# A change to a kernel

A Trainium2 kernel in Tile for eight cores. Each change is traced through the code before it is run; then its result is given, and at the end why.

## The inputs

From the reference program:

~~~python
D_MODEL = 1024
BATCH = 1
SEQ = 512
DEPTH = 2
MEM_LEN = 256
GRID_W = 64
Q_BLOCK = 128
EPS = 1e-6
ATTN_HEADS = 8
ATTN_KV_HEADS = 2
HEAD_DIM = 64
ATTN_Q_W = ATTN_HEADS * HEAD_DIM
ATTN_KV_W = ATTN_KV_HEADS * HEAD_DIM
ROPE_THETA = 10000.0
GMLP_W = 512
GMLP_GROUPS = 4
GMLP_GROUP_W = GMLP_W // GMLP_GROUPS
GMLP_CHUNK = 128
LRU_W = 512
LRU_HEADS = 8
LRU_HEAD_W = LRU_W // LRU_HEADS
CONV_W = 4
LRU_C = 8.0
N_DIR = 2
N_BRANCH = 3
XATTN_HEADS = 4
XATTN_HEAD_DIM = D_MODEL // XATTN_HEADS
D_FF = 2816
MIX_IN_W = ATTN_Q_W + 2 * ATTN_KV_W + 2 * GMLP_W + 2 * LRU_W + N_BRANCH * D_MODEL
MIX_IN_SPLITS = (
    ATTN_Q_W,
    ATTN_Q_W + ATTN_KV_W,
    ATTN_Q_W + 2 * ATTN_KV_W,
    ATTN_Q_W + 2 * ATTN_KV_W + GMLP_W,
    ATTN_Q_W + 2 * ATTN_KV_W + 2 * GMLP_W,
    ATTN_Q_W + 2 * ATTN_KV_W + 2 * GMLP_W + LRU_W,
    ATTN_Q_W + 2 * ATTN_KV_W + 2 * GMLP_W + 2 * LRU_W,
)
kernel_name = "hybrid_gated_parallel_encoder"
_first_inputs = setup_float32
~~~

The reference program's inputs, by name, type and shape, before any split over the cores:

~~~text
x: bfloat16 [1, 512, 1024]
mem: bfloat16 [1, 256, 1024]
ffn1_norm: bfloat16 [2, 1024]
ffn1_w_in: bfloat16 [2, 1024, 5632]
ffn1_w_out: bfloat16 [2, 2816, 1024]
mix_norm: bfloat16 [2, 1024]
w_mix_in: bfloat16 [2, 1024, 5888]
b_gate: bfloat16 [2, 3072]
q_norm: bfloat16 [2, 64]
k_norm: bfloat16 [2, 64]
attn_up: bfloat16 [2, 512, 1024]
gmlp_v_norm: bfloat16 [2, 512]
gmlp_ws: bfloat16 [2, 4, 128, 128]
gmlp_bs: bfloat16 [2, 4, 128]
gmlp_up: bfloat16 [2, 512, 1024]
lru_conv_w: bfloat16 [2, 4, 512]
lru_conv_b: bfloat16 [2, 512]
lru_wa: bfloat16 [2, 2, 8, 64, 64]
lru_ba: bfloat16 [2, 2, 512]
lru_wi: bfloat16 [2, 2, 8, 64, 64]
lru_bi: bfloat16 [2, 2, 512]
lru_lambda: bfloat16 [2, 2, 512]
lru_up: bfloat16 [2, 512, 1024]
w_mix_out: bfloat16 [2, 1024, 1024]
xattn_norm: bfloat16 [2, 1024]
mem_norm: bfloat16 [2, 1024]
xattn_wq: bfloat16 [2, 1024, 1024]
xattn_wkv: bfloat16 [2, 1024, 2048]
xattn_wo: bfloat16 [2, 1024, 1024]
ffn2_norm: bfloat16 [2, 1024]
ffn2_w_in: bfloat16 [2, 1024, 5632]
ffn2_w_out: bfloat16 [2, 2816, 1024]
final_norm: bfloat16 [1024]
~~~

## The kernel

This version passes the check below. Parts that the changes do not touch are left out, as marked.

~~~python
import numpy as np
from concourse import bass, mybir
BF = mybir.dt.bfloat16
F16 = mybir.dt.float16
F32 = mybir.dt.float32
U16 = mybir.dt.uint16
ACT = mybir.ActivationFunctionType
ALU = mybir.AluOpType
AX = mybir.AxisListType
CORES = ("core_a", "core_b", "hbm")
QUADS = ("core_a", "core_b")
L = 2
T = 512
HT = 256
NH = 2
D = 1024
KD = 8
FH = 352
FM = (128, 128, 96)
MEM = 256
EPS = 1e-6
GC1 = 0.7978845608028654
GC2 = 0.7978845608028654 * 0.044715
DMA_DEPTH = 3
# ... lines 25 to 51 left out
def _rope_tables():
    rows = T // 64
    row = np.repeat(np.arange(rows), 64).astype(np.float32)
    col = np.tile(np.arange(64), rows).astype(np.float32)
    inv = (10000.0 ** (-np.arange(16, dtype=np.float32) / 16)).astype(np.float32)
    ar = row[:, None] * inv[None, :]
    ac = col[:, None] * inv[None, :]
    c = np.concatenate([np.cos(ar), np.cos(ar), np.cos(ac), np.cos(ac)], axis=1)
    s = np.concatenate([-np.sin(ar), np.sin(ar), -np.sin(ac), np.sin(ac)], axis=1)
    return np.stack([c, s], axis=1).astype(np.float32)
class _Kernel:
    def __init__(self, tc, ins, out):
        self.tc, self.nc, self.ins, self.out = tc, tc.nc, ins, out
        self.wq = []
        self.todo = []
        self.gate = None
    def later(self, n):
        return self.tc.high_priority(offset=-n)
    def wload(self, out, in_):
        ins = self.nc.sync.dma_start(out=out, in_=in_)
        if len(self.wq) >= DMA_DEPTH:
            self.tc.add_manual_dep(
                ins.ins,
                self.wq[-DMA_DEPTH].ins.name,
                mybir.DependencyInfo(mybir.DependencyClass.Sync, mybir.DependencyReason.DATA),
                reason="pace",
            )
        if self.gate is not None:
            self.tc.add_manual_dep(
                ins.ins,
                self.gate.ins.name,
                mybir.DependencyInfo(mybir.DependencyClass.Sync, mybir.DependencyReason.DATA),
                reason="behind the send",
            )
            self.gate = None
        self.wq.append(ins)
        return ins
    def setup(self):
        nc, ins, cp = self.nc, self.ins, self.cp
        self.xin = cp.tile([128, 4, 128], BF, name="xin")
        nc.sync.dma_start(out=self.xin[:], in_=ins["x"][0].rearrange("(t p) f -> p t f", p=128))
        rows0 = cp.tile([2, 128], BF, name="rows0")
        nc.scalar.dma_start(out=rows0[:], in_=ins["ffn1_norm"][:, :])
        self.psp = nc.sync.partition_id()
        idf = cp.tile([128, 128], F32, name="idf")
        self.ident = cp.tile([128, 128], BF, name="ident")
        nc.vector.memset(idf[:], 1.0)
        nc.gpsimd.affine_select(
            out=idf[:], in_=idf[:], pattern=[[-1, 128]], base=0, channel_multiplier=1,
            compare_op=ALU.is_equal, fill=0.0,
        )
        nc.vector.tensor_copy(self.ident[:], idf[:])
        self.ident16 = cp.tile([128, 128], F16, name="ident16")
        nc.vector.tensor_copy(self.ident16[:], idf[:])
        self.ones = cp.tile([128, 1], BF, name="ones")
        nc.vector.memset(self.ones[:], 1.0 / (1024.0 * 256.0))
        self.mhalf = cp.tile([128, 8], F32, name="mhalf")
        nc.vector.memset(self.mhalf[:], -0.5)
        ps = self.pt.tile([128, 2], BF, name="ps_rows0", tag="sm")
        nc.tensor.transpose(ps[:], rows0[:], self.ident[0:2, 0:2])
        self.par0 = cp.tile([128, 2], F32, name="par0")
        nc.vector.tensor_scalar(out=self.par0[:], in0=ps[:], scalar1=1.0 / 16, scalar2=None, op0=ALU.mult)
        self.xres = [cp.tile([128, HT], F32, name=f"xres{h}") for h in range(NH)]
        for h in range(NH):
            px = self.pt.tile([128, 2, 128], BF, name="ps_x", tag="sm")
            for t in range(2):
                nc.tensor.transpose(px[:, t], self.xin[:, 2 * h + t], self.ident[:])
            nc.scalar.copy(self.xres[h][:], px[:].rearrange("p t f -> p (t f)"))
    def pcol(self, key, i=0):
        if key == "ffn1_norm":
            return self.par0[:, i : i + 1]
        c = self.prow[key] + i
        return self.par[:, c : c + 1]
    def param_loads(self):
        nc, ins, cp = self.nc, self.ins, self.cp
        rows = cp.tile([64, 128], BF, name="rows")
        self.rows = rows
        nc.vector.memset(rows[:], 0.0)
        r = {}
        n = 0
        def put(key, cnt, src, cols=slice(0, 128), eng=None):
            nonlocal n
            if key not in r:
                r[key] = n
                n += cnt
            (eng or nc.scalar).dma_start(out=rows[r[key] : r[key] + cnt, cols], in_=src)
        for k in ("mix_norm", "xattn_norm", "ffn2_norm"):
            put(k, 2, ins[k][:, :])
        put("final_norm", 1, ins["final_norm"][:].unsqueeze(0))
        bg = ins["b_gate"]
        put(
            "bg", 6, bg[:, :].rearrange("l (b n) -> (l b) n", b=3)[:, bass.ds(self.psp * 128, 128)], eng=nc.sync
        )
        lo, hi = slice(0, 64), slice(64, 128)
        put("mem_norm", 16, ins["mem_norm"][:, :].rearrange("l (k p) -> (l k) p", p=128))
        cw = ins["lru_conv_w"][:, :, :].rearrange("l k c -> (l k) c")
        put("conv_w", 8, cw, lo)
        put("conv_w", 8, cw, hi)
        put("conv_b", 2, ins["lru_conv_b"][:, :], lo)
        put("conv_b", 2, ins["lru_conv_b"][:, :], hi)
        for key, nm in (("ba", "lru_ba"), ("bi", "lru_bi"), ("lam", "lru_lambda")):
            put(key, 2, ins[nm][:, :, :].rearrange("l d c -> l (d c)"))
        put("gvn", 2, ins["gmlp_v_norm"][:, :], lo)
        assert n <= 64
        self.prow = r
        rope = nc.inline_tensor(_rope_tables(), name="rope_tab")
        self.rt = self.wk.tile([128, 4, 2, 64], F32, name="rt", tag="lru_a", bufs=1)
        nc.scalar.dma_start(out=self.rt[:], in_=rope[:, :, :].rearrange("(t p) c f -> p t c f", p=128))
        self.qg = cp.tile([128, 2, L, 64], BF, name="qg")
        for i, k in enumerate(("q_norm", "k_norm")):
            nc.scalar.dma_start(
                out=self.qg[:, i].rearrange("p l f -> p (l f)"),
                in_=ins[k][:, :].rearrange("l f -> (l f)").partition_broadcast(128),
            )
        self.wst = cp.tile([128, L, 2, 64], BF, name="wst")
        for i, k in enumerate(("lru_wa", "lru_wi")):
            nc.scalar.dma_start(out=self.wst[:, :, i], in_=ins[k][:, :, 0].rearrange("l d i o -> (d i) l o"))
        self.wsr = cp.tile([128, L, 128], BF, name="wsr")
        nc.scalar.dma_start(out=self.wsr[:], in_=ins["gmlp_ws"][:, 0].rearrange("l p q -> p l q"))
        self.bsr = cp.tile([64, L, 128], BF, name="bsr")
        nc.scalar.dma_start(
            out=self.bsr[:].rearrange("p l q -> p (l q)"),
            in_=ins["gmlp_bs"][:, 0, :].rearrange("l q -> (l q)").partition_broadcast(64),
        )
        self.bsb = [self.bsr[:, l] for l in range(L)]
    def param_cols(self):
        nc, cp = self.nc, self.cp
        ps = self.pt.tile([128, 64], BF, name="ps_rows", tag="sm")
        nc.tensor.transpose(ps[:], self.rows[:], self.ident[0:64, 0:64])
        self.par = cp.tile([128, 64], F32, name="par")
        nc.vector.tensor_copy(self.par[:], ps[:])
        nc.vector.tensor_scalar(out=self.par[:, 0:7], in0=self.par[:, 0:7], scalar1=1.0 / 16, scalar2=None, op0=ALU.mult)
        self.hpar = cp.tile([128, 64], F32, name="hpar")
        nc.vector.tensor_scalar(out=self.hpar[:], in0=self.par[:], scalar1=0.5, scalar2=None, op0=ALU.mult)
    def param_prep(self):
        nc, cp = self.nc, self.cp
        par, rt = self.par, self.rt
        nc.vector.tensor_scalar(out=self.qg[:, 0], in0=self.qg[:, 0], scalar1=0.125, scalar2=None, op0=ALU.mult)
        qs = cp.tile([128, 2, L, 64], BF, name="qgs")
# ... lines 191 to 195 left out
        for l in range(L):
            gc = cp.tile([128, 4, 2, 64], F32, name=f"gc{l}")
            gs = cp.tile([128, 4, 2, 64], F32, name=f"gs{l}")
# ... lines 199 to 205 left out
        self.sp4 = cp.tile([128, 2], F32, name="sp4")
        self.msp4 = cp.tile([128, 2], F32, name="msp4")
        c = self.prow["lam"]
        lam = par[:, c : c + 2]
        ab = cp.tile([128, 2], F32, name="lam_abs")
# ... lines 211 to 213 left out
        mx = cp.tile([128, 2], F32, name="lam_mx")
# ... lines 215 to 218 left out
        pw = cp.tile([128, L, 5], F32, name="convp")
        nc.vector.memset(pw[:], 0.0)
        self.dg = []
        for l in range(L):
# ... lines 223 to 226 left out
            dg = cp.tile([128, 5, 128], F16, name=f"convd{l}")
# ... lines 228 to 230 left out
        wb = cp.tile([128, L, 2, 128], BF, name="wab")
# ... lines 232 to 237 left out
        for l in range(L):
            pw = self.pt.tile([128, 128], BF, name="ps_ws", tag="sm")
            nc.tensor.transpose(pw[:], self.wsr[:, l], self.ident[:])
            wt = cp.tile([128, 128], BF, name=f"wsT{l}")
            nc.scalar.copy(wt[:], pw[:])
            self.wsT.append(wt)
        self.qT = cp.tile([128, T], F16, name="qT")
        self.kT = cp.tile([128, T], F16, name="kT")
        nc.gpsimd.memset(self.qT[:], 0.0)
        nc.gpsimd.memset(self.kT[:], 0.0)
        self.vaug = cp.tile([128, 4, 72], F16, name="vaug")
        nc.gpsimd.memset(self.vaug[:], 0.5)
        self.vn = cp.tile([128, 4, 128], F16, name="vn")
        nc.gpsimd.memset(self.vn[:], 0.0)
        self.lxp = cp.tile([128, T + 4], F16, name="lxp")
        nc.gpsimd.memset(self.lxp[:], 0.0)
    def mem_load(self):
        self.mem = self.wk.tile([128, 2, D], BF, name="mem", tag="outt", bufs=1)
        self.wload(self.mem[:], self.ins["mem"][0].rearrange("(t p) f -> p t f", p=128))
    def mem_prep(self):
        nc, cp, wk, mem = self.nc, self.cp, self.wk, self.mem
        ss = cp.tile([128, 2], F32, name="mem_ss")
        sc = wk.tile([128, D], BF, name="mem_sq", tag="t4", bufs=1)
        for t in range(2):
            nc.scalar.activation(sc[:], mem[:, t], ACT.Square, accum_out=ss[:, t : t + 1])
        nc.vector.tensor_scalar(out=ss[:], in0=ss[:], scalar1=1.0 / D, scalar2=EPS, op0=ALU.mult, op1=ALU.add)
        rs = cp.tile([128, 2], F32, name="mem_rs")
        nc.gpsimd.tensor_tensor(rs[:], ss[:], self.mhalf[:, 0:2], op=ALU.pow)
        memn = wk.tile([128, 2, D], F16, name="memn", tag="part")
        for t in range(2):
            nc.vector.tensor_scalar(out=memn[:, t], in0=mem[:, t], scalar1=rs[:, t : t + 1], scalar2=None, op0=ALU.mult)
        self.memT = cp.tile([128, KD, MEM], F16, name="memT")
        for k in range(0, KD, 2):
            pm = self.pt.tile([128, 2, 2, 128], F16, name="ps_mem", tag="sm")
            for j in range(2):
                for t in range(2):
                    nc.tensor.transpose(pm[:, j, t], memn[:, t, 128 * (k + j) : 128 * (k + j) + 128], self.ident16[:])
            nc.scalar.copy(self.memT[:, k : k + 2], pm[:].rearrange("p j t f -> p j (t f)"))
    def plan(self, us, fn):
        self.todo.append((us, fn))
    def pump(self, us):
        gate = self.cc.last_trigger if self.nsem else None
        while us > 0 and self.todo:
            t, fn = self.todo.pop(0)
            us -= t
            self.gate, gate = gate, None
            fn()
    def load_ffn(self, l, which):
        ins, wp = self.ins, self.wp
        wi = ins[f"ffn{which}_w_in"]
        wo = ins[f"ffn{which}_w_out"]
        src = wi[l].rearrange("(k p) n -> p k n", p=128)
        w = []
        def part(k, j):
            if not w:
                w.append(wp.tile([128, KD, 2, FH], BF, name="win", tag="win", bufs=2))
                w.append(wp.tile([128, 3, D], BF, name="wout", tag="wout", bufs=2))
            self.wload(w[0][:, k : k + 4, j], src[:, k : k + 4, bass.ds(self.psp * FH + j * 2816, FH)])
        for k in range(0, KD, 4):
            for j in range(2):
                self.plan(1.1, lambda k=k, j=j: part(k, j))
        self.plan(1.5, lambda: self.wload(w[1][:, 0:2], wo[l, 0:256].rearrange("(k p) n -> p k n", p=128)))
        self.plan(0.6, lambda: self.wload(w[1][0:96, 2], wo[l, 256:352]))
        return w
    def load_mix(self, l):
        ins, wp = self.ins, self.wp
        src = ins["w_mix_in"][l].rearrange("(k p) n -> p k n", p=128)
        w = {}
        def head():
            p = self.psp
            wf = w["f"] = wp.tile([128, KD, 256], BF, name="wfeat", tag="wfeat")
            wt = w["t"] = wp.tile([128, KD, 256], BF, name="wtok", tag="wtok")
            kv = (p // 4) * 64
            self.wload(wf[:, :, 128:192], src[:, :, bass.ds(p * 64 + 1792, 64)])
            for i, o in enumerate((p * 64, kv + 512, kv + 640, p * 64 + 1280)):
                self.wload(wt[:, :, 64 * i : 64 * i + 64], src[:, :, bass.ds(o, 64)])
            for i, o in enumerate((768, 2304)):
                self.wload(wf[:, :, 64 * i : 64 * i + 64], src[:, :, bass.ds(p * 64 + o, 64)])
            self.nc.gpsimd.tensor_copy(wf[:, :, 192:256], wf[:, :, 128:192])
        def gate(b):
            if "g" not in w:
                w["g"] = wp.tile([128, KD, 3, 128], BF, name="wgate", tag="wgate")
            self.wload(w["g"][:, :, b], src[:, :, bass.ds(self.psp * 128 + 2816 + b * D, 128)])
        def up(b, nm):
            if "u" not in w:
                w["u"] = wp.tile([128, 3, 4, 128], BF, name="wup", tag="wup")
            s = ins[nm][l].rearrange("(r j p) n -> j r p n", r=8, j=4, p=16)
            for j in range(4):
                self.wload(w["u"][:, b, j], s[j])
        def out():
            w["o"] = wp.tile([128, KD, 128], BF, name="wmo", tag="wmo")
            self.wload(w["o"][:], ins["w_mix_out"][l].rearrange("(k p) n -> p k n", p=128))
        self.plan(6.0, head)
        for b in range(3):
            self.plan(1.5, lambda b=b: gate(b))
        for b, nm in ((1, "gmlp_up"), (0, "attn_up"), (2, "lru_up")):
            self.plan(1.5, lambda b=b, nm=nm: up(b, nm))
        self.plan(1.5, out)
        return w
    def load_kv(self, l):
        w = []
        def part(j):
            src = self.ins["xattn_wkv"][l].rearrange("(k p) n -> p k n", p=128)
            if not w:
                w.append(self.wp.tile([128, KD, 2, 256], BF, name="wkv", tag="wkv"))
            self.wload(w[0][:, :, j], src[:, :, bass.ds((self.psp // 2) * 256 + j * D, 256)])
        for j in range(2):
            self.plan(1.5, lambda j=j: part(j))
        return w
    def load_xattn(self, l):
        ins, wp = self.ins, self.wp
        w = {}
        def q():
            w["q"] = wp.tile([128, KD, 256], BF, name="wxq", tag="wxq")
            self.wload(w["q"][:], ins["xattn_wq"][l].rearrange("(k p) n -> p k n", p=128))
        def o():
            w["o"] = wp.tile([128, KD, 128], BF, name="wxo", tag="wxo")
            self.wload(w["o"][:], ins["xattn_wo"][l].rearrange("(k p) n -> p k n", p=128))
        self.plan(1.5, q)
        self.plan(1.5, o)
        return w
    def send(self, dst, src, **pattern):
        cc = self.cc
        sem = cc.sems[self.nsem]
        self.nsem += 1
        inc = cc.remote_dma_broadcast_einops(dst, src, remote_sem=sem, **pattern)
        cc.wait_inc(sem, inc or 16, acquire=[dst])
    def send_x(self, h, gkey, gi, final=False):
        nc = self.nc
        xr = self.xres[h]
        sq = self.wk.tile([128, HT], BF, name="sq", tag="sq")
        nc.scalar.activation(sq[:], xr[:], ACT.Square)
        pay = self.wk.tile([128, HT + 4], F16, name="xpay", tag="xpay")
        g = self.pcol(gkey, gi)
        pss = self.pt.tile([128, 2], F32, name="ps_ss", tag="sm")
        for t in range(2):
            nc.tensor.matmul(pss[:, t : t + 1], lhsT=sq[:, 128 * t : 128 * t + 128], rhs=self.ones[:], start=True, stop=True)
        if final:
            xg = self.wk.tile([128, HT], F16, name="xg", tag="xg")
            nc.vector.tensor_scalar(out=xg[:], in0=xr[:], scalar1=g, scalar2=None, op0=ALU.mult)
            pf = self.pt.tile([128, 2, 128], F16, name="ps_f", tag="sm")
            for t in range(2):
                nc.tensor.transpose(pf[:, t], xg[:, 128 * t : 128 * t + 128], self.ident16[:])
            nc.vector.tensor_copy(pay[:, 0:HT], pf[:].rearrange("p t f -> p (t f)"))
        else:
            nc.vector.tensor_scalar(out=pay[:, 0:HT], in0=xr[:], scalar1=g, scalar2=None, op0=ALU.mult)
        nc.vector.tensor_copy(pay[:, HT : HT + 4].bitcast(F32), pss[:])
        self.send(self.xall[h][:].bitcast(U16), pay[:].bitcast(U16), repeat="R p f -> S p R f")
    def rstd(self, h):
        nc = self.nc
        xa = self.xall[h]
        tot = self.wk.tile([128, 2], F32, name="tot", tag="tot")
        nc.vector.reduce_sum(tot[:], xa[:, :, HT : HT + 4].bitcast(F32).rearrange("p r t -> p t r"), axis=AX.X)
        nc.vector.tensor_scalar(out=tot[:], in0=tot[:], scalar1=EPS / 256, scalar2=None, op0=ALU.add)
        rs = self.wk.tile([128, 2], F32, name="rs", tag="rs", bufs=4)
        nc.gpsimd.tensor_tensor(rs[:], tot[:], self.mhalf[:, 0:2], op=ALU.pow)
        return rs
    def rstd_bc(self, rs):
        nc = self.nc
        r16 = self.wk.tile([128, 2], F16, name="rs16", tag="rs16")
        nc.vector.tensor_copy(r16[:], rs[:])
        pr = self.pt.tile([128, HT], F32, name="ps_r", tag="sm")
        for t in range(2):
            nc.tensor.matmul(
                pr[:, 128 * t : 128 * t + 128], lhsT=r16[:, t : t + 1].to_broadcast([128, 128]), rhs=self.ident[:],
                start=True, stop=True,
            )
        rb = self.wk.tile([128, HT], F32, name="rb", tag="rb", bufs=3)
        nc.scalar.copy(rb[:], pr[:])
        return rb
    def xk(self, h, k, sl=slice(0, HT)):
        return self.xall[h][:, k, sl]
    def ffn(self, h, w):
        nc, wk = self.nc, self.wk
        win, wout = w
        rb = self.rstd_bc(self.rstd(h))
        hid = self.wk.tile([128, 3, HT], F16, name="hid", tag="hid")
        for i, m in enumerate(FM):
            p = self.pm.tile([128, 2, HT], F32, name="ps_ffn", tag="mm")
            for j in range(2):
                for k in range(KD):
                    nc.tensor.matmul(
                        p[0:m, j], lhsT=win[:, k, j, 128 * i : 128 * i + m], rhs=self.xk(h, k), start=(k == 0), stop=(k == KD - 1)
                    )
            v = wk.tile([128, 2, HT], F16, name="ffn_v", tag="ffn_v")
            nc.vector.tensor_tensor(v[0:m], p[0:m], rb[0:m].unsqueeze(1).to_broadcast([m, 2, HT]), op=ALU.mult)
            th = wk.tile([128, HT], F32, name="ffn_th", tag="ffn_th")
            nc.scalar.activation(th[0:m], v[0:m, 0], ACT.Tanh, scale=0.5)
            t = wk.tile([128, HT], F16, name="ffn_t", tag="ffn_t")
            nc.vector.scalar_tensor_tensor(t[0:m], in0=th[0:m], scalar=1.0, in1=v[0:m, 0], op0=ALU.add, op1=ALU.mult)
            nc.vector.tensor_tensor(hid[0:m, i], t[0:m], v[0:m, 1], op=ALU.mult)
        part = self.wk.tile([128, 8, HT], F16, name="part", tag="part")
        for s in range(0, 8, 2):
            p = self.pm.tile([128, 2, HT], F32, name="ps_out", tag="mm")
            for j in range(2):
                for i, m in enumerate(FM):
                    nc.tensor.matmul(
                        p[:, j], lhsT=wout[0:m, i, 128 * (s + j) : 128 * (s + j) + 128], rhs=hid[0:m, i],
                        start=(i == 0), stop=(i == 2),
                    )
            nc.scalar.copy(part[:, s : s + 2], p[:])
        self.send(self.a2a[h][:], part[:], rearrange="R p S f -> S p R f")
    def ffn_reduce(self, h):
        nc = self.nc
        p = self.pt.tile([128, HT], F32, name="ps_red", tag="sm")
        for r in range(8):
            nc.tensor.matmul(p[:], lhsT=self.ident16[:], rhs=self.a2a[h][:, r], start=(r == 0), stop=(r == 7))
        nc.vector.scalar_tensor_tensor(self.xres[h][:], in0=p[:], scalar=0.25, in1=self.xres[h][:], op0=ALU.mult, op1=ALU.add)
    def gelu2(self, out, src, shape, tag):
        nc, wk = self.nc, self.wk
        a = wk.tile([128] + shape, F32, name="g_a", tag="g_a" + tag)
        nc.scalar.activation(a[:], src, ACT.Square)
        nc.vector.tensor_scalar(out=a[:], in0=a[:], scalar1=GC2, scalar2=GC1, op0=ALU.mult, op1=ALU.add)
        nc.vector.tensor_tensor(a[:], a[:], src, op=ALU.mult)
        nc.scalar.activation(a[:], a[:], ACT.Tanh)
        nc.vector.scalar_tensor_tensor(out, in0=a[:], scalar=1.0, in1=src, op0=ALU.add, op1=ALU.mult)
    def mix_in(self, l, h, w):
        nc, wk = self.nc, self.wk
        wt, wf = w["t"], w["f"]
        rs = self.rstd(h)
        rb = self.rstd_bc(rs)
        self.rbm[h] = rb
        pl = self.pm.tile([128, HT], F32, name="ps_lx", tag="mm")
        for k in range(KD):
            nc.tensor.matmul(pl[:], lhsT=wf[:, k, 128:256], rhs=self.xk(h, k), start=(k == 0), stop=(k == KD - 1))
        nc.vector.tensor_tensor(self.lxp[0:64, 2 + HT * h : 2 + HT * h + HT], pl[0:64], rb[0:64], op=ALU.mult)
        o = 2 + T - HT * (h + 1)
        nc.vector.tensor_tensor(self.lxp[64:128, o : o + HT][:, ::-1], pl[64:128], rb[64:128], op=ALU.mult)
        p = self.pm.tile([128, 2, 256], F32, name="ps_tok", tag="mm")
        for t in range(2):
# ... lines 468 to 471 left out
        pg = self.pm.tile([128, HT], F32, name="ps_gu", tag="mm")
        for k in range(KD):
            nc.tensor.matmul(pg[:], lhsT=wf[:, k, 0:128], rhs=self.xk(h, k), start=(k == 0), stop=(k == KD - 1))
        tk = wk.tile([128, 2, 256], F32, name="tok", tag="tok")
# ... lines 476 to 479 left out
        sq = wk.tile([128, 2, 2, 64], F32, name="qk_sq", tag="qk_sq", bufs=1)
        nc.scalar.activation(sq[:], qk_in, ACT.Square)
        rq0 = wk.tile([128, 4], F32, name="qk_rs", tag="qk_rs")
        nc.vector.reduce_sum(rq0[:], sq[:].rearrange("p t c f -> p (t c) f"), axis=AX.X)
        nc.vector.tensor_scalar(out=rq0[:], in0=rq0[:], scalar1=1.0 / 64, scalar2=EPS, op0=ALU.mult, op1=ALU.add)
        rq = wk.tile([128, 2, 2], F32, name="qk_rq", tag="qk_rq")
        nc.gpsimd.tensor_tensor(rq[:].rearrange("p t c -> p (t c)"), rq0[:], self.mhalf[:, 0:4], op=ALU.pow)
        nc.scalar.copy(self.vaug[:, tt, 0:64], tk[:, :, 128:192])
        b = wk.tile([128, 2, 2, 64], F32, name="qk_b", tag="qk_b")
# ... lines 489 to 493 left out
        t1 = wk.tile([128, 2, 2, 64], F32, name="qk_t1", tag="qk_t1")
        nc.vector.tensor_tensor(t1[:], qk_in, self.GC[l][:, tt], op=ALU.mult)
        nc.vector.tensor_tensor(t1[:], t1[:], b[:], op=ALU.add)
        qk = wk.tile([128, 2, 128], F16, name="qk_o", tag="qk_o")
# ... lines 498 to 500 left out
        pq = self.pt.tile([128, 2, 128], F16, name="ps_qT", tag="sm")
# ... lines 502 to 506 left out
        g2 = wk.tile([128, 2, 64], F32, name="gv2", tag="gv2")
        self.gelu2(g2[:], tk[:, :, 192:256], [2, 64], "v")
        gsq = wk.tile([128, 2, 64], F32, name="gv_sq", tag="gv_sq")
        nc.vector.tensor_tensor(gsq[:], g2[:], g2[:], op=ALU.mult)
        gss = wk.tile([128, 2], F32, name="gv_ss", tag="gv_ss")
        nc.vector.reduce_sum(gss[:], gsq[:], axis=AX.X)
        self.send(self.gall[h][:], gss[:], repeat="R p f -> S p R f")
        self.g2v[h] = g2
        gs = wk.tile([128, HT], F32, name="gu_s", tag="gu_s", bufs=1)
        nc.vector.tensor_tensor(gs[:], pg[:], rb[:], op=ALU.mult)
        g2u = wk.tile([128, HT], F16, name="g2u", tag="g2u")
        self.gelu2(g2u[:], gs[:], [HT], "u")
        self.g2u[h] = g2u
    def gmlp(self, l, h):
        nc, wk = self.nc, self.wk
        tot = wk.tile([128, 2], F32, name="gtot", tag="gtot")
        nc.vector.reduce_sum(tot[:], self.gall[h][:].rearrange("p r t -> p t r"), axis=AX.X)
        nc.vector.tensor_scalar(out=tot[:], in0=tot[:], scalar1=1.0 / 2048, scalar2=EPS, op0=ALU.mult, op1=ALU.add)
        rv = wk.tile([128, 2], F32, name="grv", tag="grv")
        nc.gpsimd.tensor_tensor(rv[:], tot[:], self.mhalf[:, 0:2], op=ALU.pow)
        ps = self.pt.tile([128, 2, 128], F32, name="ps_sv", tag="sm")
# ... lines 528 to 533 left out
        sv = wk.tile([64, 2, 128], F16, name="gsv", tag="gsv")
# ... lines 535 to 539 left out
        pay = wk.tile([64, HT], F16, name="gpay", tag="gpay")
        nc.vector.tensor_tensor(pay[:], sv[:].rearrange("p t f -> p (t f)"), self.g2u[h][0:64], op=ALU.mult)
        self.send(self.br[1][h][:], pay[:], repeat="R (j p) f -> S (R p) j f", sizes={"p": 16, "j": 4})
    def attn(self, l, h):
        nc, wk = self.nc, self.wk
        pT2 = self.pt.tile([64, 2, 128], F16, name="ps_oT", tag="sm")
        for t in range(2):
            qb = 2 * h + t
            qs = self.qT[:, 128 * qb : 128 * qb + 128]
            p1 = self.pm.tile([128, T], F32, name="ps_s1", tag="mm")
            nc.tensor.matmul(p1[:], lhsT=qs, rhs=self.kT[:], start=True, stop=True)
            nm = wk.tile([128, 1], BF, name="nm", tag="nm")
            nc.vector.reduce_max(nm[:], p1[:], axis=AX.X, negate=True)
            p2 = self.pm.tile([128, 4, 128], F32, name="ps_s2", tag="mm")
# ... lines 554 to 556 left out
            pT = wk.tile([128, 4, 128], F16, name="pT", tag="pT")
            nc.scalar.activation(pT[:], p2[:], ACT.Exp)
            po = self.pt.tile([128, 72], F32, name="ps_o", tag="sm")
            for kb in range(4):
                nc.tensor.matmul(po[:], lhsT=pT[:, kb], rhs=self.vaug[:, kb], start=(kb == 0), stop=(kb == 3))
            rc = wk.tile([128, 1], F32, name="att_rc", tag="att_rc")
            nc.vector.reciprocal(rc[:], po[:, 64:65])
            on = wk.tile([128, 64], F16, name="att_o", tag="att_o")
            nc.vector.tensor_scalar(out=on[:], in0=po[:, 0:64], scalar1=rc[:], scalar2=None, op0=ALU.mult)
            nc.tensor.transpose(pT2[:, t], on[:], self.ident16[:])
        pay = wk.tile([64, HT], F16, name="apay", tag="apay")
        nc.scalar.copy(pay[:], pT2[:].rearrange("p t f -> p (t f)"))
        self.send(self.br[0][h][:], pay[:], repeat="R (j p) f -> S (R p) j f", sizes={"p": 16, "j": 4})
    def lru(self, l):
        nc, wk = self.nc, self.wk
        px = self.pm.tile([128, T], F32, name="ps_cv", tag="mm")
        for j in range(5):
            nc.tensor.matmul(px[:], lhsT=self.dg[l][:, j], rhs=self.lxp[:, j : j + T], start=(j == 0), stop=(j == 4))
        xc = wk.tile([128, T], F16, name="xc", tag="xcb", bufs=1)
        nc.scalar.activation(xc[:], px[:], ACT.Identity, bias=self.pcol("conv_b", l))
        th = []
        for i, key in enumerate(("ba", "bi")):
            p = self.pm.tile([128, T], F32, name="ps_ri", tag="mm")
            nc.tensor.matmul(p[:], lhsT=self.wab[l][:, i], rhs=xc[:], start=True, stop=True)
            t = wk.tile([128, T], F32, name=f"th{key}", tag="th" + key, bufs=1)
# ... lines 582 to 586 left out
        a = wk.tile([128, T], F32, name="lru_a", tag="lru_a", bufs=1)
        nc.scalar.activation(a[:], thr[:], ACT.Exp, scale=msp, bias=msp)
        nc.scalar.activation(thr[:], thr[:], ACT.Tanh, scale=sp, bias=sp)
        u = wk.tile([128, T], F32, name="lru_u", tag="lru_u", bufs=1)
# ... lines 591 to 595 left out
        hh = wk.tile([128, T], F32, name="lru_h", tag="thba", bufs=1)
# ... lines 597 to 599 left out
        for h in range(NH):
            hs = slice(HT * h, HT * h + HT)
            o = T - HT * (h + 1)
            s = wk.tile([128, HT], F16, name="lru_s", tag="lru_s", bufs=1)
            nc.vector.tensor_tensor(s[hi], hh[lo, hs], hh[hi, o : o + HT][:, ::-1], op=ALU.add)
            pay = wk.tile([128, HT], F16, name="lpay", tag="lpay")
            nc.vector.tensor_tensor(pay[hi], s[hi], self.g2u[h][hi], op=ALU.mult)
            self.lpay.append(pay)
    def lru_send(self, h):
        self.send(self.br[2][h][:], self.lpay[h][64:128], repeat="R (j p) f -> S (R p) j f", sizes={"p": 16, "j": 4})
    def gates(self, l, h, w):
        nc, wk = self.nc, self.wk
        wg = w["g"]
        gt = wk.tile([128, 3, HT], F16, name="gt", tag="gt")
        c = self.prow["bg"] + 3 * l
        for b in range(3):
            p = self.pm.tile([128, HT], F32, name="ps_g", tag="mm")
            for k in range(KD):
                nc.tensor.matmul(p[:], lhsT=wg[:, k, b], rhs=self.xk(h, k), start=(k == 0), stop=(k == KD - 1))
            nc.vector.tensor_tensor(gt[:, b], p[:], self.rbm[h][:], op=ALU.mult)
            nc.scalar.activation(gt[:, b], gt[:, b], ACT.Tanh, scale=0.5, bias=self.hpar[:, c + b : c + b + 1])
        self.gt[h] = gt
    def merge(self, l, h, w):
        nc, wk = self.nc, self.wk
        up = w["u"]
        m = wk.tile([128, 3, HT], F16, name="mg", tag="mg", bufs=1)
        for b in (1, 0, 2):
            p = self.pm.tile([128, HT], F32, name="ps_up", tag="mm")
# ... lines 628 to 631 left out
        pay = wk.tile([128, HT], F16, name="mpay", tag="mpay")
        nc.vector.tensor_tensor(pay[:], m[:, 0], m[:, 2], op=ALU.add)
        self.send(self.mall[h][:], pay[:], repeat="R p f -> S p R f")
    def mix_out(self, l, h, w):
        nc, wm = self.nc, w["o"]
        p = self.pm.tile([128, HT], F32, name="ps_mo", tag="mm")
        for k in range(KD):
            nc.tensor.matmul(p[:], lhsT=wm[:, k], rhs=self.mall[h][:, k], start=(k == 0), stop=(k == KD - 1))
        nc.vector.scalar_tensor_tensor(self.xres[h][:], in0=p[:], scalar=0.25, in1=self.xres[h][:], op0=ALU.mult, op1=ALU.add)
    def xattn_kv(self, l, w):
        nc, wk = self.nc, self.wk
        (wkv,) = w
        mg = wk.tile([128, KD, MEM], F16, name="memg", tag="outt", bufs=1)
        for k in range(KD):
            nc.vector.tensor_scalar(out=mg[:, k], in0=self.memT[:, k], scalar1=self.pcol("mem_norm", KD * l + k), scalar2=None, op0=ALU.mult)
        pk = self.pm.tile([128, 2, MEM], F32, name="ps_xk", tag="mm")
        for m in range(2):
            for k in range(KD):
                nc.tensor.matmul(pk[:, m], lhsT=wkv[:, k, 0, 128 * m : 128 * m + 128], rhs=mg[:, k], start=(k == 0), stop=(k == KD - 1))
        xk = wk.tile([128, 2, MEM], F16, name="xk", tag="xk")
        nc.scalar.copy(xk[:], pk[:])
        pv = self.pm.tile([128, 2, 256], F32, name="ps_xv", tag="mm")
        for m in range(2):
            for k in range(KD):
                nc.tensor.matmul(pv[:, m], lhsT=mg[:, k, 128 * m : 128 * m + 128], rhs=wkv[:, k, 1], start=(k == 0), stop=(k == KD - 1))
        xv = wk.tile([128, 2, 256], F16, name="xv", tag="xv")
        nc.scalar.copy(xv[:], pv[:])
        self.xkv[l] = (xk, xv)
    def xattn(self, l, h, w):
        nc, wk = self.nc, self.wk
        wq = w["q"]
        xk, xv = self.xkv[l]
        rs = self.rstd(h)
        off = self.voff
        hq = wk.tile([128, KD, 128], F16, name="hq", tag="hq")
        for k in range(0, KD, 4):
            nc.vector.tensor_copy(hq[:, k : k + 4], self.xall[h][:, k : k + 4, bass.ds(off, 128)])
        sc = wk.tile([128, 1], F32, name="xsc", tag="xsc")
        nc.vector.tensor_scalar(out=sc[:], in0=rs[:, bass.ds(self.vpar, 1)], scalar1=1.0 / 16, scalar2=None, op0=ALU.mult)
        pq = self.pm.tile([128, 2, 128], F32, name="ps_xq", tag="mm")
        for m in range(2):
            for k in range(KD):
                nc.tensor.matmul(pq[:, m], lhsT=wq[:, k, 128 * m : 128 * m + 128], rhs=hq[:, k], start=(k == 0), stop=(k == KD - 1))
        q = wk.tile([128, 2, 128], F16, name="xq", tag="xq")
        nc.scalar.copy(q[:], pq[:])
        ps = self.pm.tile([128, MEM], F32, name="ps_xs", tag="mm")
        for m in range(2):
            nc.tensor.matmul(ps[:], lhsT=q[:, m], rhs=xk[:, m], start=(m == 0), stop=(m == 1))
        nm = wk.tile([128, 2], F32, name="xnm", tag="xnm")
        nc.vector.reduce_max(nm[:, 0:1], ps[:], axis=AX.X, negate=True)
        nc.vector.tensor_tensor(nm[:, 0:1], nm[:, 0:1], sc[:], op=ALU.mult)
        P = wk.tile([128, MEM], F16, name="xP", tag="xP")
        sm = wk.tile([128, 1], F32, name="xsm", tag="xsm")
        nc.scalar.activation(P[:], ps[:], ACT.Exp, scale=sc[:], bias=nm[:, 0:1], accum_out=sm[:])
        nc.vector.reciprocal(sm[:], sm[:])
        nc.vector.tensor_scalar(out=P[:], in0=P[:], scalar1=sm[:], scalar2=None, op0=ALU.mult)
        pp = self.pt.tile([128, 2, 128], F16, name="ps_xT", tag="sm")
        for m in range(2):
            nc.tensor.transpose(pp[:, m], P[:, 128 * m : 128 * m + 128], self.ident16[:])
        PT = wk.tile([128, 2, 128], F16, name="xPT", tag="xPT")
        nc.vector.tensor_copy(PT[:], pp[:])
        po = self.pt.tile([128, 2, 128], F32, name="ps_xo", tag="sm")
        for d in range(2):
            for m in range(2):
                nc.tensor.matmul(po[:, d], lhsT=xv[:, m, 128 * d : 128 * d + 128], rhs=PT[:, m], start=(m == 0), stop=(m == 1))
        pay = wk.tile([128, 2, 128], F16, name="xopay", tag="xopay")
        nc.scalar.copy(pay[:], po[:])
        self.send(
            self.a2a[h][:], pay[:].rearrange("p d f -> p (d f)"), repeat="R p f -> S p R f"
        )
    def xattn_out(self, l, h, w):
        nc = self.nc
        wo = w["o"]
        p = self.pm.tile([128, 2, 128], F32, name="ps_xwo", tag="mm")
        for k in range(KD):
            hd, d = k // 2, k % 2
            nc.tensor.matmul(p[:], lhsT=wo[:, k], rhs=self.oall[h][:, 2 * hd : 2 * hd + 2, d], start=(k == 0), stop=(k == KD - 1))
        nc.vector.tensor_tensor(self.xres[h][:], self.xres[h][:], p[:].rearrange("p s f -> p (s f)"), op=ALU.add)
    def finish(self, h):
        nc = self.nc
        rs = self.rstd(h)
        o = self.wk.tile([128, 2, 8, 128], BF, name="outt", tag="outt", bufs=1)
        for t in range(2):
            nc.vector.tensor_scalar(
                out=o[:, t], in0=self.xall[h][:, :, 128 * t : 128 * t + 128], scalar1=rs[:, t : t + 1], scalar2=None, op0=ALU.mult
            )
            r0 = HT * h + 128 * t
            nc.sync.dma_start(out=self.out[0, r0 : r0 + 128, :], in_=o[:, t].rearrange("p r f -> p (r f)"))
    def run(self):
# ... lines 721 to 727 left out
        ):
            self.cp, self.wp, self.wk, self.pm, self.pt = cp, wp, wk, pm, pt
            two = range(NH)
            self.xall = [cp.tile([128, 8, HT + 4], F16, name=f"xall{h}") for h in two]
            self.a2a = [cp.tile([128, 8, HT], F16, name=f"a2a{h}") for h in two]
            self.mall = self.a2a
            self.oall = [t[:].rearrange("p r (d f) -> p r d f", d=2) for t in self.a2a]
            self.gall = [cp.tile([128, 8, 2], F32, name=f"gall{h}") for h in two]
            self.br = [[cp.tile([128, 4, HT], F16, name=f"br{b}_{h}") for h in two] for b in range(3)]
            shared = [t[:] for t in (*self.xall, *self.a2a, *self.gall)]
            shared += [t[:] for b in self.br for t in b]
            self.rbm, self.g2v, self.g2u, self.gt, self.xkv = [None] * 2, [None] * 2, [None] * 2, [None] * 2, [None] * 2
            self.nsem = 0
            with tc.collective(replica_groups=[list(range(8))], shared_outs=shared, sems=52) as cc:
                self.cc = cc
                self.body()
    def body(self):
        nc = self.nc
        two = range(NH)
# ... lines 747 to 751 left out
        self.plan(1.5, self.mem_load)
        w_kv = self.load_kv(0)
        w_mix = self.load_mix(0)
        w_x = self.load_xattn(0)
        w_f2 = self.load_ffn(0, 2)
        self.pump(5.5)
        for h in two:
            self.send_x(h, "ffn1_norm", 0)
        self.param_loads()
        self.pump(13)
        self.param_cols()
        for l in range(L):
            more = l + 1 < L
            self.ffn(0, w_f1)
            self.pump(4)
            if l == 0:
                self.mem_prep()
                self.xattn_kv(0, w_kv)
                self.param_prep()
            self.ffn(1, w_f1)
            self.pump(4)
            for h in two:
                self.ffn_reduce(h)
                self.send_x(h, "mix_norm", l)
                self.pump(3)
            if more:
                w_kv = self.load_kv(l + 1)
                w_f1 = self.load_ffn(l + 1, 1)
            for h in two:
                self.mix_in(l, h, w_mix)
                self.pump(2)
# ... lines 783 to 797 left out
            for h in two:
                self.mix_out(l, h, w_mix)
                self.send_x(h, "xattn_norm", l)
                self.pump(2)
            if more:
                w_mix = self.load_mix(l + 1)
            for h in two:
                self.xattn(l, h, w_x)
                self.pump(1)
            for h in two:
                self.xattn_out(l, h, w_x)
                self.send_x(h, "ffn2_norm", l)
                self.pump(3)
            if more:
                w_x = self.load_xattn(l + 1)
                w_f2n = self.load_ffn(l + 1, 2)
            for h in two:
                self.ffn(h, w_f2)
                self.pump(4)
            if more:
                self.xattn_kv(l + 1, w_kv)
            for h in two:
                self.ffn_reduce(h)
                if more:
                    self.send_x(h, "ffn1_norm", l + 1)
                else:
                    self.send_x(h, "final_norm", 0, final=True)
                self.pump(3)
# ... lines 826 to 829 left out
def kernel(tc, ins, outs):
    _Kernel(tc, ins, outs[0]).run()
~~~

## The check

Each version is built for the chip and then run in the instruction-level simulator with its race detector on. The run must end, and the outputs must be finite and agree with the reference within bounds. A version can fail by a data race, a semaphore race, a deadlock, NaN or inf, wrong values, a read of memory that it has not written, or a refusal by the build. The simulator fills memory that was never written with NaN and refuses most reads of bytes that still belong to an earlier tile. Tile gives a tile its slot at its first write; tiles of one tag take their slots in the order in which the code first writes them, while other ready work may be reordered; a deadlock over slots is found when the kernel is built.

## Change 1, to the kernel above

~~~diff
--- before.py
+++ after.py
@@ -65,6 +65,21 @@
         self.wq = []
         self.todo = []
         self.gate = None
+        self.pool_last = None
+        self.small = []
+    def pooled(self, ins):
+        if self.pool_last is not None:
+            self.tc.add_manual_dep(
+                ins.ins,
+                self.pool_last.ins.name,
+                mybir.DependencyInfo(mybir.DependencyClass.NoSync, mybir.DependencyReason.DATA),
+                reason="pool order",
+            )
+        self.pool_last = ins
+        return ins
+    def pow(self, out, in_):
+        n = in_.shape[-1]
+        self.pooled(self.nc.gpsimd.tensor_tensor(out, in_, self.mhalf[:, 0:n], op=ALU.pow))
     def later(self, n):
         return self.tc.high_priority(offset=-n)
     def wload(self, out, in_):
@@ -85,6 +100,10 @@
             )
             self.gate = None
         self.wq.append(ins)
+        for _ in range(2 if len(self.wq) > 4 else 0):
+            if self.small:
+                o, i = self.small.pop(0)
+                self.nc.sync.dma_start(out=o, in_=i)
         return ins
     def setup(self):
         nc, ins, cp = self.nc, self.ins, self.cp
@@ -93,6 +112,9 @@
         rows0 = cp.tile([2, 128], BF, name="rows0")
         nc.scalar.dma_start(out=rows0[:], in_=ins["ffn1_norm"][:, :])
         self.psp = nc.sync.partition_id()
+        warm = cp.tile([128, 1], F32, name="warm")
+        nc.vector.memset(warm[:], 0.0)
+        nc.scalar.activation(warm[:], warm[:], ACT.Tanh)
         idf = cp.tile([128, 128], F32, name="idf")
         self.ident = cp.tile([128, 128], BF, name="ident")
         nc.vector.memset(idf[:], 1.0)
@@ -129,18 +151,20 @@
         nc.vector.memset(rows[:], 0.0)
         r = {}
         n = 0
-        def put(key, cnt, src, cols=slice(0, 128), eng=None):
+        def later(out, in_):
+            self.small.append((out, in_))
+        def put(key, cnt, src, cols=slice(0, 128)):
             nonlocal n
             if key not in r:
                 r[key] = n
                 n += cnt
-            (eng or nc.scalar).dma_start(out=rows[r[key] : r[key] + cnt, cols], in_=src)
+            later(rows[r[key] : r[key] + cnt, cols], src)
         for k in ("mix_norm", "xattn_norm", "ffn2_norm"):
             put(k, 2, ins[k][:, :])
         put("final_norm", 1, ins["final_norm"][:].unsqueeze(0))
         bg = ins["b_gate"]
         put(
-            "bg", 6, bg[:, :].rearrange("l (b n) -> (l b) n", b=3)[:, bass.ds(self.psp * 128, 128)], eng=nc.sync
+            "bg", 6, bg[:, :].rearrange("l (b n) -> (l b) n", b=3)[:, bass.ds(self.psp * 128, 128)]
         )
         lo, hi = slice(0, 64), slice(64, 128)
         put("mem_norm", 16, ins["mem_norm"][:, :].rearrange("l (k p) -> (l k) p", p=128))
@@ -156,20 +180,20 @@
         self.prow = r
         rope = nc.inline_tensor(_rope_tables(), name="rope_tab")
         self.rt = self.wk.tile([128, 4, 2, 64], F32, name="rt", tag="lru_a", bufs=1)
-        nc.scalar.dma_start(out=self.rt[:], in_=rope[:, :, :].rearrange("(t p) c f -> p t c f", p=128))
+        later(self.rt[:], rope[:, :, :].rearrange("(t p) c f -> p t c f", p=128))
         self.qg = cp.tile([128, 2, L, 64], BF, name="qg")
         for i, k in enumerate(("q_norm", "k_norm")):
-            nc.scalar.dma_start(
+            later(
                 out=self.qg[:, i].rearrange("p l f -> p (l f)"),
                 in_=ins[k][:, :].rearrange("l f -> (l f)").partition_broadcast(128),
             )
         self.wst = cp.tile([128, L, 2, 64], BF, name="wst")
         for i, k in enumerate(("lru_wa", "lru_wi")):
-            nc.scalar.dma_start(out=self.wst[:, :, i], in_=ins[k][:, :, 0].rearrange("l d i o -> (d i) l o"))
+            later(out=self.wst[:, :, i], in_=ins[k][:, :, 0].rearrange("l d i o -> (d i) l o"))
         self.wsr = cp.tile([128, L, 128], BF, name="wsr")
-        nc.scalar.dma_start(out=self.wsr[:], in_=ins["gmlp_ws"][:, 0].rearrange("l p q -> p l q"))
+        later(out=self.wsr[:], in_=ins["gmlp_ws"][:, 0].rearrange("l p q -> p l q"))
         self.bsr = cp.tile([64, L, 128], BF, name="bsr")
-        nc.scalar.dma_start(
+        later(
             out=self.bsr[:].rearrange("p l q -> p (l q)"),
             in_=ins["gmlp_bs"][:, 0, :].rearrange("l q -> (l q)").partition_broadcast(64),
         )
@@ -262,7 +286,7 @@
             nc.scalar.activation(sc[:], mem[:, t], ACT.Square, accum_out=ss[:, t : t + 1])
         nc.vector.tensor_scalar(out=ss[:], in0=ss[:], scalar1=1.0 / D, scalar2=EPS, op0=ALU.mult, op1=ALU.add)
         rs = cp.tile([128, 2], F32, name="mem_rs")
-        nc.gpsimd.tensor_tensor(rs[:], ss[:], self.mhalf[:, 0:2], op=ALU.pow)
+        self.pow(rs[:], ss[:])
         memn = wk.tile([128, 2, D], F16, name="memn", tag="part")
         for t in range(2):
             nc.vector.tensor_scalar(out=memn[:, t], in0=mem[:, t], scalar1=rs[:, t : t + 1], scalar2=None, op0=ALU.mult)
@@ -305,7 +329,7 @@
         w = {}
         def head():
             p = self.psp
-            wf = w["f"] = wp.tile([128, KD, 256], BF, name="wfeat", tag="wfeat")
+            wf = w["f"] = wp.tile([128, KD, 192], BF, name="wfeat", tag="wfeat")
             wt = w["t"] = wp.tile([128, KD, 256], BF, name="wtok", tag="wtok")
             kv = (p // 4) * 64
             self.wload(wf[:, :, 128:192], src[:, :, bass.ds(p * 64 + 1792, 64)])
@@ -313,7 +337,6 @@
                 self.wload(wt[:, :, 64 * i : 64 * i + 64], src[:, :, bass.ds(o, 64)])
             for i, o in enumerate((768, 2304)):
                 self.wload(wf[:, :, 64 * i : 64 * i + 64], src[:, :, bass.ds(p * 64 + o, 64)])
-            self.nc.gpsimd.tensor_copy(wf[:, :, 192:256], wf[:, :, 128:192])
         def gate(b):
             if "g" not in w:
                 w["g"] = wp.tile([128, KD, 3, 128], BF, name="wgate", tag="wgate")
@@ -361,6 +384,7 @@
         sem = cc.sems[self.nsem]
         self.nsem += 1
         inc = cc.remote_dma_broadcast_einops(dst, src, remote_sem=sem, **pattern)
+        self.pooled(cc.last_trigger)
         cc.wait_inc(sem, inc or 16, acquire=[dst])
     def send_x(self, h, gkey, gi, final=False):
         nc = self.nc
@@ -390,7 +414,7 @@
         nc.vector.reduce_sum(tot[:], xa[:, :, HT : HT + 4].bitcast(F32).rearrange("p r t -> p t r"), axis=AX.X)
         nc.vector.tensor_scalar(out=tot[:], in0=tot[:], scalar1=EPS / 256, scalar2=None, op0=ALU.add)
         rs = self.wk.tile([128, 2], F32, name="rs", tag="rs", bufs=4)
-        nc.gpsimd.tensor_tensor(rs[:], tot[:], self.mhalf[:, 0:2], op=ALU.pow)
+        self.pow(rs[:], tot[:])
         return rs
     def rstd_bc(self, rs):
         nc = self.nc
@@ -407,10 +431,12 @@
         return rb
     def xk(self, h, k, sl=slice(0, HT)):
         return self.xall[h][:, k, sl]
+    def ffn_pre(self, h):
+        self.rbf[h] = self.rstd_bc(self.rstd(h))
     def ffn(self, h, w):
         nc, wk = self.nc, self.wk
         win, wout = w
-        rb = self.rstd_bc(self.rstd(h))
+        rb = self.rbf[h]
         hid = self.wk.tile([128, 3, HT], F16, name="hid", tag="hid")
         for i, m in enumerate(FM):
             p = self.pm.tile([128, 2, HT], F32, name="ps_ffn", tag="mm")
@@ -425,7 +451,7 @@
             nc.scalar.activation(th[0:m], v[0:m, 0], ACT.Tanh, scale=0.5)
             t = wk.tile([128, HT], F16, name="ffn_t", tag="ffn_t")
             nc.vector.scalar_tensor_tensor(t[0:m], in0=th[0:m], scalar=1.0, in1=v[0:m, 0], op0=ALU.add, op1=ALU.mult)
-            nc.vector.tensor_tensor(hid[0:m, i], t[0:m], v[0:m, 1], op=ALU.mult)
+            self.last_hid = nc.vector.tensor_tensor(hid[0:m, i], t[0:m], v[0:m, 1], op=ALU.mult)
         part = self.wk.tile([128, 8, HT], F16, name="part", tag="part")
         for s in range(0, 8, 2):
             p = self.pm.tile([128, 2, HT], F32, name="ps_out", tag="mm")
@@ -459,7 +485,9 @@
         self.rbm[h] = rb
         pl = self.pm.tile([128, HT], F32, name="ps_lx", tag="mm")
         for k in range(KD):
-            nc.tensor.matmul(pl[:], lhsT=wf[:, k, 128:256], rhs=self.xk(h, k), start=(k == 0), stop=(k == KD - 1))
+            nc.tensor.matmul(
+                pl[:], lhsT=wf[:, k, 128:192].unsqueeze(1).to_broadcast([128, 2, 64]), rhs=self.xk(h, k), start=(k == 0), stop=(k == KD - 1)
+            )
         nc.vector.tensor_tensor(self.lxp[0:64, 2 + HT * h : 2 + HT * h + HT], pl[0:64], rb[0:64], op=ALU.mult)
         o = 2 + T - HT * (h + 1)
         nc.vector.tensor_tensor(self.lxp[64:128, o : o + HT][:, ::-1], pl[64:128], rb[64:128], op=ALU.mult)
@@ -483,7 +511,7 @@
         nc.vector.reduce_sum(rq0[:], sq[:].rearrange("p t c f -> p (t c) f"), axis=AX.X)
         nc.vector.tensor_scalar(out=rq0[:], in0=rq0[:], scalar1=1.0 / 64, scalar2=EPS, op0=ALU.mult, op1=ALU.add)
         rq = wk.tile([128, 2, 2], F32, name="qk_rq", tag="qk_rq")
-        nc.gpsimd.tensor_tensor(rq[:].rearrange("p t c -> p (t c)"), rq0[:], self.mhalf[:, 0:4], op=ALU.pow)
+        self.pow(rq[:].rearrange("p t c -> p (t c)"), rq0[:])
         nc.scalar.copy(self.vaug[:, tt, 0:64], tk[:, :, 128:192])
         b = wk.tile([128, 2, 2, 64], F32, name="qk_b", tag="qk_b")
         for s in range(2):
@@ -523,7 +551,7 @@
         nc.vector.reduce_sum(tot[:], self.gall[h][:].rearrange("p r t -> p t r"), axis=AX.X)
         nc.vector.tensor_scalar(out=tot[:], in0=tot[:], scalar1=1.0 / 2048, scalar2=EPS, op0=ALU.mult, op1=ALU.add)
         rv = wk.tile([128, 2], F32, name="grv", tag="grv")
-        nc.gpsimd.tensor_tensor(rv[:], tot[:], self.mhalf[:, 0:2], op=ALU.pow)
+        self.pow(rv[:], tot[:])
         ps = self.pt.tile([128, 2, 128], F32, name="ps_sv", tag="sm")
         for t in range(2):
             tt = 2 * h + t
@@ -661,7 +689,7 @@
         nc, wk = self.nc, self.wk
         wq = w["q"]
         xk, xv = self.xkv[l]
-        rs = self.rstd(h)
+        rs = self.rsx[h]
         off = self.voff
         hq = wk.tile([128, KD, 128], F16, name="hq", tag="hq")
         for k in range(0, KD, 4):
@@ -736,7 +764,7 @@
             self.br = [[cp.tile([128, 4, HT], F16, name=f"br{b}_{h}") for h in two] for b in range(3)]
             shared = [t[:] for t in (*self.xall, *self.a2a, *self.gall)]
             shared += [t[:] for b in self.br for t in b]
-            self.rbm, self.g2v, self.g2u, self.gt, self.xkv = [None] * 2, [None] * 2, [None] * 2, [None] * 2, [None] * 2
+            self.rbm, self.rbf, self.rsx, self.g2v, self.g2u, self.gt, self.xkv = [None] * 2, [None] * 2, [None] * 2, [None] * 2, [None] * 2, [None] * 2, [None] * 2
             self.nsem = 0
             with tc.collective(replica_groups=[list(range(8))], shared_outs=shared, sems=52) as cc:
                 self.cc = cc
@@ -754,26 +782,31 @@
         w_mix = self.load_mix(0)
         w_x = self.load_xattn(0)
         w_f2 = self.load_ffn(0, 2)
-        self.pump(5.5)
+        self.param_loads()
+        self.pump(2.2)
         for h in two:
             self.send_x(h, "ffn1_norm", 0)
-        self.param_loads()
         self.pump(13)
-        self.param_cols()
         for l in range(L):
             more = l + 1 < L
+            for h in two:
+                self.ffn_pre(h)
             self.ffn(0, w_f1)
             self.pump(4)
             if l == 0:
-                self.mem_prep()
-                self.xattn_kv(0, w_kv)
-                self.param_prep()
+                with self.tc.issue_after(self.last_hid.ins):
+                    self.param_cols()
+                    self.mem_prep()
+                    self.xattn_kv(0, w_kv)
+                    self.param_prep()
+            self.ffn_reduce(0)
+            self.send_x(0, "mix_norm", l)
+            self.pump(3)
             self.ffn(1, w_f1)
             self.pump(4)
-            for h in two:
-                self.ffn_reduce(h)
-                self.send_x(h, "mix_norm", l)
-                self.pump(3)
+            self.ffn_reduce(1)
+            self.send_x(1, "mix_norm", l)
+            self.pump(3)
             if more:
                 w_kv = self.load_kv(l + 1)
                 w_f1 = self.load_ffn(l + 1, 1)
@@ -801,6 +834,8 @@
                 self.pump(2)
             if more:
                 w_mix = self.load_mix(l + 1)
+            for h in two:
+                self.rsx[h] = self.rstd(h)
             for h in two:
                 self.xattn(l, h, w_x)
                 self.pump(1)
@@ -812,11 +847,12 @@
                 w_x = self.load_xattn(l + 1)
                 w_f2n = self.load_ffn(l + 1, 2)
             for h in two:
+                self.ffn_pre(h)
+            for h in two:
                 self.ffn(h, w_f2)
                 self.pump(4)
-            if more:
-                self.xattn_kv(l + 1, w_kv)
-            for h in two:
+                if more and h == 1:
+                    self.xattn_kv(l + 1, w_kv)
                 self.ffn_reduce(h)
                 if more:
                     self.send_x(h, "ffn1_norm", l + 1)
~~~

### Trace

1. The hunks in diff order.
 - `__init__`: adds `pool_last`, `small`, `pooled` (a NoSync edge between consecutive Pool items) and `pow`.
 - `wload`: from the fifth load on, pops two entries of `small` onto the SP queue.
 - `setup`: a `warm` tile [128,1] and one Tanh.
 - `param_loads`: every small DMA goes to `small` instead of being issued.
 - `mem_prep`, `rstd`, `mix_in`, `gmlp`: Pool `pow` goes through the helper.
 - `load_mix`: `wfeat` shrinks from 256 to 192 columns and its Pool copy goes.
 - `send`: `self.pooled(cc.last_trigger)`.
 - `ffn`: `rb` comes from `rbf[h]`, filled by `ffn_pre`; `last_hid` is recorded.
 - `mix_in`: lhsT becomes a broadcast [128,2,64].
 - `xattn`: `rs` comes from `rsx[h]`. `run`: the new lists.
 - `body`: `param_loads` earlier, first pump 2.2 for 5.5, parameter work under `issue_after`, reduce and send of half 0 before `ffn(1)`, `rsx` filled before `xattn`, last loop fused.

2. Are all entries of `small` issued before their readers? Entries through `put`: three norms, `final_norm`, `bg`, `mem_norm`, two `conv_w`, two `conv_b`, `ba`/`bi`/`lam`, `gvn`: 3+1+1+1+2+2+3+1 = 14. Then rope 1, `qg` 2, `wst` 2, `wsr` 1, `bsr` 1: 21 in all.
 The line that plans `w_f1` is left out. `pump(5.5)` and the use of `w_f1` before any other plan put it first, with costs 1.1×4, 1.5, 0.6.
 `pump(2.2)` runs two parts (2.2-1.1-1.1 = 0): loads 1 and 2, no pops. `pump(13)` runs 1.1, 1.1, 1.5, 0.6 (8.7 left), `mem_load` (7.2), two kv parts (4.2), then `head` at 6.0 (-1.8). That is 2+2+1+2+7 = 14 loads, so `wq` reaches 16.
 Loads 5 to 16 pop 2 each, 24 slots for 21 entries, so the list is empty before `param_cols`. `pump(4)` follows as further margin.

3. Are the postponed DMAs legal and ordered? `nc.vector.memset(rows[:], 0.0)` is traced in `param_loads`, before any pop, and the pops write `rows` afterwards. The `bg` source uses `self.psp`, a value of `nc.sync`; pops are `self.nc.sync.dma_start`, so the register belongs to the issuing engine. The Trainium skill's DMA page puts plain, non-casting transfers on either SP or ACT; no dtype changed. `rt` shares tag `lru_a` (bufs=1) and is first written at a pop, well before `lru` writes its own. The local `later(out, in_)` shadows no method, and both keyword names match.

4. Does the smaller first pump leave a weight unloaded at use? The budget is 3.3 lower from the start. `ffn(0)` at l=0: all six `w_f1` items ran in step 2. `xattn_kv(0)`: both kv parts and `mem` ran.
 Later pumps: `pump(4)` runs three gates; `pump(3)` two `up`; `pump(4)` the last `up`, `out`, `q`; `pump(3)` `o` and two `win` parts. So `mix_in`, `merge`, `mix_out` and `xattn` have their tiles. The two `pump(2)` of `mix_in` run 1.1+1.1 and then 1.5+0.6, finishing `w_f2`.
 Counting none of the left-out pumps, `mix_out` runs kv(1) and two `win` parts, `xattn` two more, and `pump(3)` after `xattn_out(0)` runs 1.5, 0.6 and `head`. Every `w` is filled before its reader. Left-out pumps can only add.

5. Can a load be first written too early for its slot? `win` has bufs=2, so `f2(1)` takes the slot of `f2(0)`. On the count above, its first part falls in the `pump(4)` after `ffn(1, w_f2)`. Left-out pumps could bring it forward to between `ffn(0)` and `ffn(1)`. Then that DMA waits for `ffn(1)`'s matmuls, and those need `w_f2`, already issued, and `xall[1]`, whose send needs no SP load. No cycle forms.

6. Two `rb` tiles now live together; does bufs=3 suffice? `ffn_pre` takes slots A and B, `mix_in(0)` takes C, `mix_in(1)` takes A after `ffn(0)`. The next `ffn_pre` pair takes B, last read in `ffn(1)`, and C, held by `rbm[0]` until `gates`, which must run before `merge`. Every reader of the old tile is traced before the new write. For `rs`, bufs=4: `rsx` holds two, and `xattn` itself allocates none.

7. Does sending half 0 before `ffn(1)` overwrite bytes a peer still reads? `send_x(0, "mix_norm")` writes the peers' `xall[0]`. Its data passes through `ffn_reduce(0)`, which reads all eight blocks of `a2a[0]`, so every peer has already sent its `part`. `part` comes from `hid`, and `hid` from the matmuls over `xall[0]` and from `rb`, hence after `rstd(0)`. No peer still reads `xall[0]`. `ffn(1)` touches only `xall[1]` and `a2a[1]`. The fused loop has the same shape: `xattn` finished with `xall[0]` long before. The send count and trace order of semaphores are the same on each core.

8. Could the Pool chain deadlock? Each edge points to the previously traced item, and each `pow` or trigger awaits data from earlier trace positions. `ffn_pre(1)` sits before `ffn(0)`'s send and needs `xall[1]`, sent by all cores in `send_x(1)`, earlier. `cc.last_trigger` carries `.ins`, as `self.gate.ins.name` already uses it. That it is set when `remote_dma_broadcast_einops` returns cannot be read from the printed code; this is a residual risk.
 `pow` operands: the last dimensions are 2, 2, 4, 2, within `mhalf` [128,8], all in SBUF, so no PSUM reaches Pool.

9. Does `issue_after(self.last_hid.ins)` close a loop? It holds the block's VectorE instructions behind the last `hid` write of `ffn(0)`. `ffn(0)` reads `rbf[0]`, `win` and `xall[0]`, none produced in the block. `memn` shares tag `part`, but is traced after `ffn(0)`'s `part`, whose release depends on its send alone. `param_cols` still precedes `send_x(0, "mix_norm")` and `mem_norm`'s use.

10. Is the broadcast lhsT right? Pattern: 128 partitions, step 0 ×2, step 1 ×64, so 128 columns, with columns 64-127 repeating 0-63. The removed copy gave exactly that. Output `pl` is [128,256] fp32, 1 KiB, in one bank. The Trainium skill's SBUF page takes partitions from dim 0 and gives later dims element steps; dim 0 is untouched here. `rstd_bc` already has a zero-step lhsT, though with a single free dim. No reader of `wf[:, :, 192:256]` remains in the printed lines; `ps_gu` uses 0:128.

11. Remaining places. `warm` is written before Tanh reads it. `rbf` and `rsx` are created in `run` before `body`. `xattn_kv(l+1)` at h=1 follows its loads; its `memg` takes slot `outt` after the old `memg`'s readers.

12. Weighing: no certain fault appears. The riskiest new access is the read of `self.rows` and the other parameter tiles after deferred DMAs; the 24 pop slots of step 2 close it against 21 entries. The residual risks are the two-dim broadcast lhsT and the timing of `last_trigger`. The forecast is a pass.

Verdict before the run: it passes the check (chance of passing: 80 in 100).

### Result

The version was refused by the build.

~~~text
AssertionError: matmul: the stationary operand (lhsT) lowers to [[1536, 128], [0, 2], [1, 64]], which must be a [K, M] pattern with exactly one free dimension (got 3 dims including the partition dim); slice or rearrange lhsT so its free dims merge (the compiler back end: "RHS AP can only have one free dimension")
~~~

## Trying a fix

The message refuses the stationary operand of one matmul. The printed line that lowers to its numbers is `lhsT=wf[:, k, 128:192].unsqueeze(1).to_broadcast([128, 2, 64])` in `mix_in`: a `wfeat` row is 8 x 192 = 1536 elements over 128 partitions, then step 0 twice, then step 1 over 64. Steps 0 and 1 cannot merge into one free dimension, so no slicing of 192 columns yields 128 by this route. The zero-step lhsT in `rstd_bc` has a single free dimension and is legal. The repair tried here fills both halves of `lxp` without the repeated columns or the removed Pool copy. Rows 64 to 127 of `pl` only repeated rows 0 to 63, so one 64-column product, read twice, suffices and keeps the narrower tile. No other printed matmul has the slip.

~~~diff
--- before.py
+++ after.py
@@ -486,10 +486,8 @@
         pl = self.pm.tile([128, HT], F32, name="ps_lx", tag="mm")
         for k in range(KD):
-            nc.tensor.matmul(
-                pl[:], lhsT=wf[:, k, 128:192].unsqueeze(1).to_broadcast([128, 2, 64]), rhs=self.xk(h, k), start=(k == 0), stop=(k == KD - 1)
-            )
+            nc.tensor.matmul(pl[0:64], lhsT=wf[:, k, 128:192], rhs=self.xk(h, k), start=(k == 0), stop=(k == KD - 1))
         nc.vector.tensor_tensor(self.lxp[0:64, 2 + HT * h : 2 + HT * h + HT], pl[0:64], rb[0:64], op=ALU.mult)
         o = 2 + T - HT * (h + 1)
-        nc.vector.tensor_tensor(self.lxp[64:128, o : o + HT][:, ::-1], pl[64:128], rb[64:128], op=ALU.mult)
+        nc.vector.tensor_tensor(self.lxp[64:128, o : o + HT][:, ::-1], pl[0:64], rb[0:64], op=ALU.mult)
         p = self.pm.tile([128, 2, 256], F32, name="ps_tok", tag="mm")
         for t in range(2):
~~~

The lhsT now has one free dimension of 64, and `pl[0:64]` is all that is read. `rb` holds the same row on every partition, so both products keep their values. The second VectorE write moves partitions 0 to 63 onto 64 to 127; `lru` already writes `s[hi]` from `hh[lo]`, likely the same move. No tile or bank is added. The remaining risk is a fault hidden behind the refusal, such as scheduling under the Pool order or `issue_after`; a pass is more likely. Chance of passing: 79 in 100.

The patched version passed the check.

The run bears out that the single-free-dimension operand clears the refusal, and nothing behind it fails the check; the patched version was not run on a chip. The patch cures the fault for the check: the narrow `wfeat` and the removed Pool copy both stay, and no order is added. The guess over left-out lines, that `hi` and `lo` in `lru` make "likely the same move", was not tested by itself. No other printed lhsT needs mending.

## Why change 1 failed

The deciding rule comes from the build's message: a stationary operand is a [K, M] pattern with exactly one free dimension. Two free dims merge only when the outer step equals the inner step times the inner count; that would be 64 here, and this broadcast's outer step is 0. Before the change, the Pool `tensor_copy` stored the repeated columns, so `wf[:, k, 128:256]` was a single run. The intended values were right; only the form was refused.

On a chip. The build refuses this version, so no program exists and nothing reaches a chip.

The trace in hindsight. Step 10 went wrong. It wrote out the pattern correctly, "step 0 ×2, step 1 ×64", and judged it by its values and by dim 0. The SBUF rule it cited concerns where an operand's partitions come from, and the operand kept to that rule.

It then leaned on `r16[:, t : t + 1].to_broadcast([128, 128])`, while noting "though with a single free dim". That difference is the fault. Step 12 was wrong to write "no certain fault appears" and to call the read of `self.rows` the riskiest access; it left the broadcast lhsT as a residual risk. Every other printed lhsT has one free dim: `win[:, k, j, ...]`, `sq[:, ...]`, `self.ident16[:]`. The printed matmul operand with two free dims that do not merge, `self.oall[h][:, 2 * hd : 2 * hd + 2, d]`, is an rhs. So the new form had no precedent among the printed stationary operands and should have weighed more.

The patched version shows that the repeated rows were not needed: the second VectorE product can read `pl[0:64]` as well. Step 2's recount holds: 21 entries against 24 pop slots over loads 5 to 16. The pump sums of steps 4 and 5 also hold for the printed pumps.

To carry over. When a change rewrites a matmul's lhsT, for example with a broadcast in place of a stored copy, write out the lowered pattern and check that its free dims merge into one; a zero-step dim in front of a unit-step run does not merge.
